# A change to a kernel

A Trainium2 kernel in raw Bass. Each change is traced through the code before it is run; then its result is given, and at the end why.

## The inputs

From the reference program:

~~~python
D_MODEL = 1024
BATCH = 1
SEQ = 256
DEPTH = 1
CTX_LEN = 256
GRID_W = 64
GLA_HEADS = 4
GLA_DK = 128
GLA_DV = 256
GLA_RANK = 16
GLA_TAU = 16.0
GLA_CHUNK = 64
GLA_QK = GLA_HEADS * GLA_DK
GLA_V = GLA_HEADS * GLA_DV
RET_HEADS = 4
RET_DK = 128
RET_DV = 256
RET_CHUNK = 128
RET_QK = RET_HEADS * RET_DK
RET_V = RET_HEADS * RET_DV
ROPE_BASE = 10000.0
N_GROUPS = 4
EXPERTS_PER_GROUP = 8
N_EXPERTS = N_GROUPS * EXPERTS_PER_GROUP
TOP_K = 2
EXPERT_FF = 256
MOE_BLOCK = 128
NORM_EPS = 1e-6
IN_SPLITS = (GLA_QK, GLA_QK, GLA_V, GLA_V, GLA_RANK, GLA_RANK,
             RET_QK, RET_QK, RET_V, RET_V, D_MODEL, D_MODEL)
IN_WIDTH = sum(IN_SPLITS)
HEAD_DIM = 64
ROPE_THETA = 10000.0
EPS = 1e-6
ATTN_SCALE = HEAD_DIM ** -0.5
Q_BLOCK = 128
DSA_HEADS = 8
DSA_Q_RANK = 256
DSA_KV_RANK = 128
IDX_HEADS = 8
IDX_DIM = 64
IDX_SCALE = IDX_HEADS ** -0.5 * IDX_DIM ** -0.5
DSA_TOPK_MAX = 256
NSA_HEADS = 8
NSA_KV_HEADS = 2
NSA_GROUP = NSA_HEADS // NSA_KV_HEADS
CMP_BLOCK = 32
def setup_inputs(seed=0):
    out = dict(first_inputs(seed))
    for name, value in second_inputs(seed + 1).items():
        if name != "x":
            out[name + "_2"] = value
    return out
def setup_inputs(seed=0):
    import zlib
    import numpy as np
    out = dict(_drawn_inputs(seed))
    spreads = {}
    factors = {'b_router_group': 8.0,
     'b_router_expert': 2.759,
     'norm1_g_2': 2.772,
     'dsa_cq_g_2': 3.261,
     'dsa_ckv_g_2': 8.0,
     'idx_k_ln_g_2': 3.867,
     'idx_k_ln_b_2': 4.706,
     'dsa_qn_g_2': 8.0,
     'dsa_kn_g_2': 8.0,
     'nsa_cmp_pe_2': 8.0,
     'nsa_qn_g_2': 8.0,
     'nsa_kn_g_2': 8.0,
     'norm2_g_2': 8.0,
     'mem_norm_g_2': 8.0,
     'xq_norm_g_2': 8.0,
     'xk_norm_g_2': 8.0,
     'norm3_g_2': 9.602}
    for name, (base, spread) in spreads.items():
        noise = np.random.default_rng([zlib.crc32(name.encode()), seed]).standard_normal(out[name].shape)
        drawn = base * np.exp(spread * noise) if base else spread * noise
        out[name] = __import__('jax').numpy.asarray(drawn.astype(out[name].dtype))
    for name, factor in factors.items():
        out[name] = (out[name] * factor).astype(out[name].dtype)
    return out
~~~

## The kernel

This version passes the check below. Parts that the changes do not touch are left out, as marked.

~~~python
import numpy as np
import concourse.bass as bass
from concourse import mybir
from contextlib import ExitStack
F32 = mybir.dt.float32
U32 = mybir.dt.uint32
ALU = mybir.AluOpType
ACT = mybir.ActivationFunctionType
AX = mybir.AxisListType
P = 128
L = 256
NT = L // P
D = 1024
KD = D // P
HEADS, DK, DV = 4, 128, 256
RANK = 16
TAU = 16.0
EPS = 1e-6
GROUPS, PER_GROUP = 4, 8
# ... lines 20 to 25 stand in the diff
TOPK = 64
NCMP = 15
IDX_SCALE = 8 ** -0.5 * 64 ** -0.5
KV0 = 968
XH, XD = 4, 128
FF2 = 4096
TW = 2048
TC = TW // KD
RING = 6
NB = 4
def const_layout():
    sizes = [("ident", P), ("perm", P), ("upper", P), ("ones", P), ("lower", P), ("after", P),
             ("before", P), ("decay", HEADS * 2 * L), ("qdec", 2 * HEADS * L), ("kdec", 16),
             ("cosf", L), ("sinf", L), ("cos2", 64), ("sin2", 64), ("cosc", 32), ("sinc", 32),
             ("causal", 384), ("cmask", 30), ("tie4", 4), ("tie32", 32), ("slots", 64)]
    at, where = 0, {}
# ... lines 42 to 45 left out
def constants():
    where, n = const_layout()
    c = np.zeros((P, n), np.float32)
    def put(name, a):
        at, m = where[name]
# ... lines 51 to 104 left out
def offsets(table):
    at, where = 0, {}
# ... lines 107 to 110 left out
PROJ = ("gk0", "gk1", "gv0", "gv1")
TURNS = (2, 3, 7, 8, 4, 5, 6, 0, 1)
def plan():
    sums, freed = [], []
# ... lines 115 to 144 left out
    for i in range(8):
# ... lines 146 to 149 left out
        if i >= 4:
            sums.append(f"ad{i - 4}")
            freed.extend([("sum", len(sums))] * 4)
    sums.extend(["g1a", "g1b", "mod2"])
    sums.extend(f"ot{k}" for k in range(8))
    sums.extend(["g2a", "g2b"])
    for j in range(4):
        tile(f"bg{j}")
        tile(f"br{j}")
    for j in range(4):
        tile(f"wo{j}")
# ... lines 161 to 167 stand in the diff
        tile(f"pj{j}")
    sums.extend(["kb", "cT0", "cT1"])
    tile("qd0", "qd1", "qi0", "qi1")
    sums.append("kvd")
    tile("ck0", "ck1")
# ... lines 173 to 191 left out
SUMS, FREED, MOE_AT, MOE_SUMS = plan()
NO = {name: n for n, name in enumerate(SUMS)}
def program(nc, stream, cdram, coldram, rowdram, biasdram, x, ctxt, cvec, wlr_d, wr_d, mem, wukv_d, out):
# ... lines 195 to 198 left out
    with st:
        def sb(name, shape):
            return st.enter_context(nc.sbuf_tensor(name, shape, F32))
        def sem(name):
            return st.enter_context(nc.semaphore(name))
        ring = sb("ring", [P, RING, TW])
# ... lines 205 to 207 left out
        hTl = sb("hTl", [P, KD * L])
        hTc = sb("hTc", [P, KD * L])
# ... lines 210 to 213 left out
        mod2 = sb("mod2", [P, 16])
# ... lines 215 to 226 left out
        over_i = st.enter_context(nc.sbuf_tensor("over_i", [P, 1], mybir.dt.int32))
# ... lines 228 to 234 left out
        def C(name):
            at, n = where[name]
            return consts[:, at:at + n]
# ... lines 238 to 243 left out
        def region(at, *dims):
            n = int(np.prod(dims))
            v = arena[:, at:at + n]
            names = "abcd"[:len(dims)]
            if len(dims) == 1:
                return v
            return v.rearrange("p (%s) -> p %s" % (" ".join(names), " ".join(names)),
                               **{names[k]: dims[k] for k in range(1, len(dims))})
        ident, ones = C("ident"), C("ones")
        hl = hTl[:, :].rearrange("p (k t) -> p k t", k=KD)
        hc = hTc[:, :].rearrange("p (k t) -> p k t", k=KD)
        QK, V, ST, FA, LC, LL, CX, SC, GT = 0, 4096, 8192, 12288, 14336, 16384, 18432, 24576, 25600
# ... lines 256 to 266 left out
        kd_g, kd_r = region(FA, 2, NT, 512), region(LC, 2, NT, 512)
        fac = [region(FA, 2048), region(LC, 2048)]
        gkc, gvc = region(CX, NT, 512), region(CX + 1024, NT, 1024)
        rkc, rvc = region(CX + 3072, NT, 512), region(CX + 4096, NT, 1024)
        mT = region(CX, 16, L)
        og = [hTc[:, :].rearrange("p (h v) -> p h v", h=8), region(CX + 4096, 8, DV)]
        scT = [region(SC, 512), region(SC + 512, 512)]
        gate = [region(GT, NT, DV), region(GT + 512, NT, DV)]
        oT = region(QK, 16, L)
        g1bc, g2bc = region(V, D), region(V + 1024, D)
        ada2 = region(LL, 4 * TC)
        tmp = [region(V + 3072, 512), region(V + 3584, 512)]
        yT = region(ST, KD, L)
        hlat = region(ST + 2048, NT, D)
# ... lines 281 to 294 stand in the diff
        e1 = region(rout + 96, NT, 32)
        oh1 = region(rout + 160, NT, 32)
        oh2 = region(rout + 224, NT, 32)
        oh = region(rout + 288, NT, 32)
        r2 = [region(rout + 352 + 2 * k, NT) for k in range(12)]
        memx = hTc[:, :].rearrange("p (i d) -> p i d", i=NT)
# ... lines 301 to 305 left out
        h1T = region(FA, KD, L)
        PC = 1792
        p2 = region(LC, NT, PC)
        R = region(17920, NT, 36, HD)
# ... lines 310 to 346 left out
        bank = [st.enter_context(nc.psum_tensor(f"bank{k}", [P, 512], F32)) for k in range(8)]
        X, Y = bank[4], bank[5]
        O = [bank[6], bank[7]]
        acc = bank[4:8]
        tile_loaded = [sem(f"tile_loaded{k}") for k in range(RING)]
        tables_in, consts_in, x_in, out_done = sem("tables_in"), sem("consts_in"), sem("x_in"), sem("out_done")
        cv_in, cols_in, small_in = sem("cv_in"), sem("cols_in"), sem("small_in")
        rows_in, reload_in, bias_in, nfin_in = sem("rows_in"), sem("reload_in"), sem("bias_in"), sem("nfin_in")
        sum_ready, sum_taken = sem("sum_ready"), sem("sum_taken")
        ada_ready, rows_ready, adaT_ready, mod_ready = sem("ada_ready"), sem("rows_ready"), sem("adaT_ready"), sem("mod_ready")
        sc_ready = sem("sc_ready")
        squares, means, roots, normed = sem("squares"), sem("means"), sem("roots"), sem("normed")
        lr_ones, rows_zero = sem("lr_ones"), sem("rows_zero")
        la_ready, ctxk_ready = sem("la_ready"), sem("ctxk_ready")
        factors, scores, scores_taken, values, values_taken = (
            sem("factors"), sem("scores"), sem("scores_taken"), sem("values"), sem("values_taken"))
        head_var, head_root, og_ready = sem("head_var"), sem("head_root"), sem("og_ready")
        gbc_ready, mod2_ready, y_done, res_done = sem("gbc_ready"), sem("mod2_ready"), sem("y_done"), sem("res_done")
        rt_sub, rt_exp, rt_dv, rt_ev = sem("rt_sub"), sem("rt_exp"), sem("rt_dv"), sem("rt_ev")
        oh_ready, over_ready, acc_open = sem("oh_ready"), sem("over_ready"), sem("acc_open")
        class Round:
            def __init__(self, tag):
                self.g_done, self.u_done = sem(tag + "gates_done"), sem(tag + "ups_done")
                self.xg_ready, self.xg_taken = sem(tag + "gathered"), sem(tag + "gathered_taken")
                self.t_ready, self.t_taken = sem(tag + "turned"), sem(tag + "turned_taken")
                self.y_ready, self.y_taken = sem(tag + "downs_done"), sem(tag + "downs_taken")
                self.p_ready, self.pw_ready = sem(tag + "places"), sem(tag + "weighted")
# ... lines 374 to 382 stand in the diff
        heads_ready, cT_ready, bl_ready = sem("heads_ready"), sem("cT_ready"), sem("bl_ready")
        idx_q_ready, pool_step = sem("idx_q_ready"), sem("pool_step")
        kc_ready, gates_ready = sem("kc_ready"), sem("gates_ready")
        idx_ready, idx_relu, idx_taken = sem("idx_ready"), sem("idx_relu"), sem("idx_taken")
        cs_ready, cs_sub, cs_exp = sem("cs_ready"), sem("cs_sub"), sem("cs_exp")
        s_ready, s_max, probs, pt_ready, pt_taken, av_done = (
            sem("s_ready"), sem("s_max"), sem("probs"), sem("pt_ready"), sem("pt_taken"), sem("av_done"))
        o_read, o_taken, x1_done = sem("o_read"), sem("o_taken"), sem("x1_done")
        kx_ready, qx_ready, ox_ready = sem("kx_ready"), sem("qx_ready"), sem("ox_ready")
        tile0_done = sem("tile0_done")
        ff_ready, ffo_done, x_final = sem("ff_ready"), sem("ffo_done"), sem("x_final")
        act_step, dve_step = sem("act_step"), sem("dve_step")
        block = st.enter_context(nc.Block())
        @block.sync
        def _(sp):
            def load(t):
                if t >= RING:
# ... lines 400 to 432 stand in the diff
                sp.dma_start(out[0, P * i:P * i + P, :], hlat[:, i, :]).then_inc(out_done, 16)
            sp.wait_ge(out_done, 16 * NT)
        @block.gpsimd
        def _(pool):
            pool.dma_start(rows[:, :], rowdram.partition_broadcast(P)).then_inc(rows_in, 16)
            pool.memset(ada_rows, 0.0).then_inc(rows_zero, 1)
            pool.wait_ge(sum_ready, NO["fac3"] + 1)
# ... lines 440 to 447 left out
            for i in range(NT):
                src, dst = R[:, i, 16:24, :], R2[:, i, 16:24, :]
# ... lines 450 to 452 left out
                for half, (u, v, op) in enumerate(((x1, x2, ALU.subtract), (x2, x1, ALU.add))):
# ... lines 454 to 457 left out
                    pool.tensor_tensor(dst[:, :, 32 * half:32 * half + 32], pt1, pt2, op).then_inc(pool_step, 1)
# ... lines 459 to 461 left out
        def _(act):
# ... lines 463 to 472 left out
            def take(name):
                assert NO[name] == taken.n, (name, SUMS[taken.n])
                act.wait_ge(sum_ready, NO[name] + 1)
                return bank[NO[name] % NB]
            def copy(name, dst, func=ACT.Copy, scale=1.0, two=256):
                b = take(name)
                act.activation(dst, b[:, :].rearrange("p (a b) -> p a b", b=two), func, scale=scale).then_inc(sum_taken, 1)
                taken.one()
            def turn_scaled(name, dst, k, gain):
                b = take(name)
                for n in range(2):
                    act.activation(dst[:, 2 * k + n, :], b[:, 256 * n:256 * n + 256], ACT.Copy,
                                   scale=col(gain, 2 * k + n)).then_inc((act_step, sum_taken)[n], 1)
# ... lines 486 to 527 left out
            for k in range(KD):
                b = take(f"x{k}")
                act.activation(hc[:, k, :], b[:, 0:L], ACT.Identity, bias=mod1[:, 2 * k + 1:2 * k + 2],
                               scale=mod1[:, 16 + 2 * k + 1:16 + 2 * k + 2]).then_inc(act_step, 1)
                step.one()
                act.activation(hl[:, k, :], b[:, L:2 * L], ACT.Identity, bias=mod1[:, 2 * k:2 * k + 1],
                               scale=mod1[:, 16 + 2 * k:16 + 2 * k + 1]).then_inc(sum_taken, 1)
# ... lines 535 to 580 left out
            def decays(h):
# ... lines 582 to 595 left out
                for d in range(2):
                    for i in range(2):
                        act.activation(f[:, d, 128 * i:128 * i + 128], B[:, d, 128 * i:128 * i + 128], ACT.Exp,
                                       scale=-1.0 / TAU, bias=m[:, 0, d, i:i + 1]).then_inc(act_step, 1)
                        step.one()
                        act.activation(f[:, d, 256 + 128 * i:384 + 128 * i], B[:, d, 128 * i:128 * i + 128], ACT.Exp,
                                       scale=1.0 / TAU, bias=m[:, 1, d, i:i + 1]).then_inc(act_step, 1)
# ... lines 603 to 606 left out
                    act.activation(f[:, d, 768:896], B[:, d, far:far + 128], ACT.Exp,
                                   scale=-1.0 / TAU, bias=m[:, 0, d, 2:3]).then_inc(act_step, 1)
                    step.one()
                    last = act.activation(f[:, d, 896:1024], B[:, d, near:near + 128], ACT.Exp,
                                          scale=1.0 / TAU, bias=m[:, 1, d, 2:3])
# ... lines 612 to 643 left out
            for name in ("g1a", "g1b", "mod2"):
                b = take(name)
                if name == "mod2":
                    src = b[:, :].rearrange("p (s n g r) -> p s g n r", s=2, n=2, g=4)[:, :, :, :, 0]
                    dst = mod2[:, :].rearrange("p (s g n) -> p s g n", s=2, g=4)
# ... lines 649 to 656 left out
            for k in range(8):
                if k < 4:
                    b = take(f"ot{k}")
                    act.activation(oT[:, 2 * k, :], b[:, 0:256], ACT.Copy, scale=col("gla_norm", 0)).then_inc(act_step, 1)
                    step.one()
                    act.activation(oT[:, 2 * k + 1, :], b[:, 256:512], ACT.Copy, scale=col("gla_norm", 1)).then_inc(sum_taken, 1)
# ... lines 663 to 665 left out
            for q, name in enumerate(("g2a", "g2b")):
                act.wait_ge(gbc_ready, q + 1)
                b = take(name)
                act.activation(tmp[q], b[:, :], ACT.Copy).then_inc(sum_taken, 1)
# ... lines 670 to 672 left out
            for j in range(4):
                for br in ("bg", "br"):
                    if n >= 2:
                        act.wait_ge(y_done, n - 1)
                    copy(f"{br}{j}", tmp[n % 2].rearrange("p (a b) -> p a b", a=2))
                    n += 1
            for j in range(4):
                if j < 2:
                    act.wait_ge(y_done, 7 + j)
# ... lines 682 to 691 left out
            for k in range(4):
                b = take(f"h2{k}")
                act.activation(h2T[:, 2 * k, :], b[:, 0:256], ACT.Identity, bias=mod2[:, 2 * k:2 * k + 1],
                               scale=mod2[:, 8 + 2 * k:9 + 2 * k]).then_inc(act_step, 1)
                step.one()
                act.activation(h2T[:, 2 * k + 1, :], b[:, 256:512], ACT.Identity, bias=mod2[:, 2 * k + 1:2 * k + 2],
                               scale=mod2[:, 9 + 2 * k:10 + 2 * k]).then_inc(sum_taken, 1)
                taken.one()
            b = take("rt")
            act.activation(lg, b[:, 0:128].rearrange("p (a b) -> p a b", a=2)[:, :, 0:36], ACT.Copy).then_inc(sum_taken, 1)
            taken.one()
            preload(ACT.Exp)
            act.wait_ge(rt_sub, 1)
            act.activation(ge, ge, ACT.Exp).then_inc(rt_exp, 1)
# ... lines 706 to 733 stand in the diff
            over = act.value_load(over_i[0:1, 0:1], min_val=0, max_val=1)
            with act.If(over > 0):
                with act.Fori(0, L // CAP - 1) as r:
                    experts(more, r)
            def squares_as_ready(ready, first, per_tile):
# ... lines 739 to 763 left out
            for n in range(2):
                act.activation(cT[:, n, :], b[:, 256 * n:256 * n + 256], ACT.Copy,
                               scale=col("cq_g", n)).then_inc((act_step, sum_taken)[n], 1)
# ... lines 767 to 769 left out
            act.activation(cT[:, 2, :], b[:, 0:256], ACT.Copy, scale=col("ckv_g", 0)).then_inc(sum_taken, 1)
# ... lines 771 to 779 left out
            act.activation(R[:, :, 24, :], bv[:, :, 0:HD], ACT.Copy).then_inc(act_step, 1)
# ... lines 781 to 819 left out
            for n in range(3 * H2 + 3):
                if n < 3 * H2:
# ... lines 822 to 826 left out
                    for i, (a, z) in enumerate(((0, 128), (128, 384))):
                        act.activation(sS[n % 3][:, a:z], sS[n % 3][:, a:z], ACT.Exp,
                                       bias=smx[:, 2 * (n % 4) + i:2 * (n % 4) + i + 1],
# ... lines 830 to 867 left out
            for n in range(XH + 1):
                if n < XH:
                    act.wait_ge(s_max, 3 * H2 + n + 1)
                    for i in range(NT):
                        act.activation(xP[n % 2][:, 256 * i:256 * i + 256], bank[4 + n % 2][:, 256 * i:256 * i + 256], ACT.Exp,
                                       scale=XD ** -0.5, bias=smx[:, 2 * n + i:2 * n + i + 1],
# ... lines 874 to 902 left out
        def _(pe):
# ... lines 904 to 985 left out
            for i in range(4):
                for d in range(2):
# ... lines 988 to 990 left out
                    kind, j = PROJ[i][:2], PROJ[i][2]
# ... lines 992 to 1001 left out
            after, before = C("after"), C("before")
# ... lines 1003 to 1046 left out
            for i in range(8):
# ... lines 1048 to 1084 left out
                if i >= 4:
                    modulation(fresh(f"ad{i - 4}"), 0, 1).then_inc(sum_ready, 1)
            pe.wait_ge(sum_taken, NO["ad3"] + 1)
            def spread(name, b2, n0):
# ... lines 1089 to 1097 left out
                mm.then_inc(sum_ready, 1)
# ... lines 1099 to 1102 left out
            for k in range(8):
# ... lines 1104 to 1108 left out
                mm.then_inc(sum_ready, 1)
            spread("g2a", 3, 0)
            spread("g2b", 3, 2)
            pe.wait_ge(sum_taken, NO["ot7"] + 1)
# ... lines 1113 to 1115 left out
            pe.wait_ge(y_done, 8)
# ... lines 1117 to 1119 left out
            for k in range(4):
                b = fresh(f"h2{k}")
                for n in range(2):
                    for j in range(NT):
                        mm = pe.transpose(b[:, 256 * n + 128 * j:256 * n + 128 * j + 128],
                                          xn2[:, j, 256 * k + 128 * n:256 * k + 128 * n + 128], ident)
                mm.then_inc(sum_ready, 1)
            pe.wait_ge(sum_taken, NO["h23"] + 1)
            b = fresh("rt")
            wrv = wr[:, :].rearrange("p (k n) -> p k n", k=KD)
            for j in range(NT):
                for k in range(KD):
                    mm = pe.matmul(b[:, 64 * j:64 * j + 36], h2T[:, k, 128 * j:128 * j + 128], wrv[:, k, :],
                                   start=(k == 0), stop=(k == KD - 1))
# ... lines 1134 to 1219 stand in the diff
            pe.wait_ge(sum_taken, NO["p3"] + 1)
            for j in range(7):
                token_rows(f"pj{j}", tile(), h1T)
            pe.wait_ge(sum_taken, NO["pj6"] + 1)
            b = fresh("kb")
            for kv in range(2):
                for j in range(NT):
                    mm = pe.transpose(b[:, 256 * kv + 128 * j:256 * kv + 128 * j + 128],
                                      p2[:, j, KV0 + 128 * kv:KV0 + 128 * kv + 128], ident)
            mm.then_inc(sum_ready, 1)
            pe.wait_ge(cT_ready, 1)
            for name, tiles in (("cT0", (0, 1)), ("cT1", (2,))):
# ... lines 1232 to 1236 left out
                mm.then_inc(sum_ready, 1)
# ... lines 1238 to 1240 left out
            for q, name in enumerate(("qd", "qi")):
                for j in range(NT):
# ... lines 1243 to 1246 left out
                    mm.then_inc(sum_ready, 1)
# ... lines 1248 to 1250 left out
            mm.then_inc(sum_ready, 1)
            pe.wait_ge(bl_ready, 4)
            for kv, name in enumerate(("ck", "cv")):
                tile()
                w = ring[:, (t.n - 1) % RING, :].rearrange("p (l e) -> p l e", l=32)
                for g in range(2):
# ... lines 1257 to 1260 left out
                    mm.then_inc(sum_ready, 1)
# ... lines 1262 to 1289 left out
            for par in range(2):
                r = slice(64 * par, 64 * par + 64)
                for j in range(NT):
                    for hh in range(4):
                        h = 2 * hh + par
                        at = 64 * j + 16 * hh
# ... lines 1296 to 1313 left out
            def head(n):
                kind, h = divmod(n, H2)
                if kind < 2:
                    g = h // 4
                    at = KV0 + 256 * (kind + 1) + 128 + HD * g
# ... lines 1319 to 1321 left out
            for n in range(3 * H2 + 3):
                if n < 3 * H2:
                    q, k, half, _ = head(n)
# ... lines 1325 to 1338 left out
                if m >= 0:
# ... lines 1340 to 1345 left out
                    T = pT[m % 3]
# ... lines 1347 to 1426 left out
        def _(dve):
            step = Count()
            def W(ins):
                ins.then_inc(dve_step, 1)
                dve.wait_ge(dve_step, step.one())
# ... lines 1432 to 1659 left out
            dve.tensor_tensor(r2[5], r2[4], r2[3], ALU.subtract).then_inc(rt_dv, 1)
            dve.tensor_tensor(oh, oh1, oh2, ALU.add).then_inc(oh_ready, 1)
            dve.wait_ge(rt_exp, 1)
            S(dve.tensor_reduce(r2[7], ge, AX.X, ALU.add))
            dve.wait_ge(dve_step, step.one())
            dve.wait_ge(rt_ev, 1)
            S(dve.scalar_tensor_tensor(r2[8], r2[6], 1.0, r2[7], ALU.add, ALU.mult))
            dve.wait_ge(dve_step, step.one())
            S(dve.reciprocal(r2[9], r2[8]))
            dve.wait_ge(dve_step, step.one())
            S(dve.tensor_tensor(r2[10], r2[9], r2[6], ALU.mult))
            dve.wait_ge(dve_step, step.one())
            S(dve.tensor_tensor(oh1, oh1, b2(r2[9], 32), ALU.mult))
            step.one()
            S(dve.tensor_tensor(oh2, oh2, b2(r2[10], 32), ALU.mult))
            dve.wait_ge(dve_step, step.one())
# ... lines 1676 to 1721 stand in the diff
                dve.wait_ge(main.added, 1)
                dve.memset(sil, 0.0).then_inc(more.added, 1)
                with dve.Fori(0, L // CAP - 1) as r:
                    experts(more, r, False)
                dve.wait_ge(more.added, L // CAP)
            dve.wait_ge(main.added, 1)
            gated = [tmp[0], tmp[1], sil_hid, tmp[0]]
            for n in range(5):
                if n < 4:
                    if n == 3:
                        dve.wait_ge(moe_done, 1)
                    S(dve.tensor_tensor(gated[n], acc[n][:, :], g2bc[:, 512 * (n % 2):512 * (n % 2) + 512], ALU.mult))
# ... lines 1734 to 1746 left out
            for i in range(NT):
                dve.tensor_scalar(xn2[:, i, :], hlat[:, i, :], rs[:, i:i + 1], None, ALU.mult).then_inc(normed, 1)
# ... lines 1749 to 1846 left out
            for br in range(2):
                at = KV0 + 256 * (br + 1)
# ... lines 1849 to 1929 left out
            def finish(g):
                dve.wait_ge(o_read, g + 1)
                T = tm[g % 2].rearrange("p (i h e) -> p i h e", i=NT, h=4)
# ... lines 1933 to 1937 left out
                at = (512 if g < 4 else 0) + HD * h0
                for i in range(NT):
                    o = OA[:, i, at:at + 256].rearrange("p (h e) -> p h e", h=4)
                    rb = r[:, i, :].unsqueeze(2).broadcast_to([P, 4, HD])
                    if g < 4:
                        W(dve.tensor_tensor(T[:, i, :, :], T[:, i, :, :], rb, ALU.mult))
                        ins = dve.tensor_tensor(o, o, T[:, i, :, :], ALU.add)
                    else:
                        ins = dve.tensor_tensor(o, T[:, i, :, :], rb, ALU.mult)
# ... lines 1947 to 2024 left out
            for n in range(4):
# ... lines 2026 to 2028 left out
                dve.tensor_tensor(hs, hs, acc[n][:, :], ALU.add).then_inc(x_final, 1)
def column_tile(w, at, width=TC):
# ... lines 2031 to 2035 left out
def stream_of(a):
# ... lines 2037 to 2058 left out
    for i in range(PAIRS):
# ... lines 2060 to 2065 left out
    for kv in range(2):
        w = a["w_nsa_cmp_2"][0, kv].transpose(1, 0, 2).reshape(HD, TW)
        s.append(np.concatenate([w, w], 0))
    s += [column_tile(a["w_out_2"][0], 256 * j) for j in range(4)]
    s += [column_tile(a["w_xq_2"][0], 256 * j) for j in range(2)]
    for j in range(2):
# ... lines 2072 to 2078 stand in the diff
        return np.asarray(v).reshape(-1, P).T
    ba = a["b_ada"][0]
    cols = np.concatenate([cl(ba[0:1024]), cl(ba[1024:2048]), cl(a["norm_mix"][0]), cl(ba[3072:4096]),
                           cl(ba[4096:5120]), cl(a["norm_ffn"][0]), cl(a["gla_norm"][0]), cl(a["norm1_g_2"][0]),
                           cl(a["norm2_g_2"][0]), cl(a["mem_norm_g_2"][0]), cl(a["norm3_g_2"][0]),
                           cl(a["dsa_cq_g_2"][0]), cl(a["dsa_ckv_g_2"][0]), cl(a["xq_norm_g_2"][0]),
# ... lines 2085 to 2089 left out
    bias = np.concatenate([ba[2048:3072], ba[5120:6144], a["norm_final"]])
    cvec = np.stack([cl(a["c"][0]), cl(a["c_ctx"])], 2).reshape(P, KD * 2)
# ... lines 2092 to 2112 left out
~~~

## The check

Each version is built for the chip and then run in the instruction-level simulator with its race detector on. The run must end, and the outputs must be finite and agree with the reference within bounds. A version can fail by a data race, a semaphore race, a deadlock, NaN or inf, wrong values, a read of memory that it has not written, or a refusal by the build. The simulator fills memory that was never written with NaN and refuses most reads of bytes that still belong to an earlier tile.

## Change 1, to the kernel above

~~~diff
--- before.py
+++ after.py
@@ -20,6 +20,9 @@
 EXPERTS, FF = 32, 256
 PAIRS = EXPERTS // 2
 CAP = 64
+CT = CAP // NT
+QUADS = PAIRS // 2
+MOE_RING = 3 * EXPERTS // 2
 BIG = 1e30
 HD = 64
 H2 = 8
@@ -161,7 +164,7 @@
     sums.extend(f"h2{k}" for k in range(4))
     sums.extend(["rt", "rank"])
     moe_at, moe_sums = len(freed), len(sums)
-    for i in range(PAIRS):
+    for i in range(1, PAIRS, 2):
         freed.extend([("g", i + 1)] * 2 + [("u", i + 1)] * 2 + [("y", 2 * i + 2)] * 2)
     sums.extend(f"p{k}" for k in range(4))
     for j in range(7):
@@ -281,14 +284,15 @@
         xn2 = region(QK, NT, D)
         rout = QK + 2048
         h2T = region(FA, KD, L)
-        Pm, Pw = region(LC, NT, 2 * CAP), region(LC + 256, NT, 2 * CAP)
+        Pm, Pw = region(LC, NT, 4 * CT), region(LC + 256, 4 * CAP)
         sil, hid = region(LC + 512, FF), region(LC + 768, FF)
         sil_hid = region(LC + 512, 512)
-        hT_PT = region(LC + 1024, 512)
-        xgs = region(LC + 1536, KD, 2 * CAP)
+        hT_PT = region(LC + 1024, 384)
+        xgs = [region(ST, KD, 4 * CAP), region(FA, KD, 4 * CAP)]
         ysb = region(LC + 2560, D)
         pos, cw = region(LC + 3584, NT, 36), region(LC + 3712, NT, 36)
-        rank = region(LC + 3840, 3, 64)
+        rank = region(LC + 3840, 2, NT, 32)
+        spare = [hTl[:, :], hTc[:, :], region(SC, TW), region(CX, TW), region(CX + TW, TW), region(CX + 2 * TW, TW)]
         lg = region(rout, NT, 36)
         ge = region(rout + 80, NT, 4)
         sel = region(rout + 88, NT, 4)
@@ -374,9 +378,11 @@
                 self.sil_ready, self.hid_ready = sem(tag + "silus"), sem(tag + "hidden")
                 self.added = sem(tag + "added")
         main, more = Round("moe_"), Round("more_")
-        main.ahead, more.ahead = 0, 1
+        main.ahead, more.ahead = 0, 2
         moved = sem("moved")
+        spare_loaded = [sem(f"spare_loaded{k}") for k in range(RING)]
         more_loaded = [sem(f"more_loaded{k}") for k in range(RING)]
+        more_spare = [sem(f"more_spare{k}") for k in range(RING)]
         moe_done, x2_ready = sem("moe_done"), sem("x2_ready")
         mem_in = sem("mem_in")
         head_ms, head_rt = sem("head_ms"), sem("head_rt")
@@ -400,33 +406,58 @@
                     kind, n = FREED[t - RING]
                     sp.wait_ge({"sum": sum_ready, "ada": ada_ready, "g": main.g_done, "u": main.u_done,
                                 "y": main.y_ready, "ffo": ffo_done}[kind], n)
-                sp.dma_start(ring[:, t % RING, :], stream[t]).then_inc(tile_loaded[t % RING], 16)
+                at = t if t < MOE_AT + MOE_RING else t + MOE_RING
+                sp.dma_start(ring[:, t % RING, :], stream[at]).then_inc(tile_loaded[t % RING], 16)
+            def load_spare(s):
+                sp.dma_start(spare[s], stream[MOE_AT + s]).then_inc(spare_loaded[s], 16)
             sp.dma_start(memx, mem.rearrange("b (i p) d -> p (b i) d", p=P)).then_inc(mem_in, 16)
-            for t in range(MOE_AT + RING):
+            branches = MOE_AT - 12
+            for t in range(MOE_AT):
                 load(t)
-            with sp.Fori(1, PAIRS) as i:
-                for s in range(RING):
-                    if s < 4:
-                        sp.wait_ge((main.g_done, main.u_done)[s // 2], i)
-                    else:
-                        sp.wait_ge(main.y_ready, i * 2)
-                    p = (MOE_AT + s) % RING
-                    sp.dma_start(ring[:, p, :], stream[i * RING + (MOE_AT + s)]).then_inc(tile_loaded[p], 16)
+                if t == branches + 1:
+                    sp.wait_ge(sum_ready, NO["m7"] + 1)
+                    load_spare(0)
+                if t == branches + 5:
+                    sp.wait_ge(sum_ready, NO["ot7"] + 1)
+                    load_spare(1)
+                    sp.wait_ge(values_taken, 8)
+                    load_spare(2)
+            sp.wait_ge(y_done, 8)
+            for s in range(3, RING):
+                load_spare(s)
+            for s in range(RING):
+                kind, n = FREED[MOE_AT + s - RING]
+                assert kind == "sum"
+                sp.wait_ge(sum_ready, n)
+                p = (MOE_AT + s) % RING
+                sp.dma_start(ring[:, p, :], stream[MOE_AT + RING + s]).then_inc(tile_loaded[p], 16)
+            with sp.Fori(1, QUADS) as q:
+                for h in range(2):
+                    for s in range(RING):
+                        if s < 4:
+                            sp.wait_ge((main.g_done, main.u_done)[s // 2], q * 2 + (h - 1))
+                        else:
+                            sp.wait_ge(main.y_ready, q * 4 + (2 * h - 2))
+                        p = (MOE_AT + s) % RING
+                        dst, landed = ((spare[s], spare_loaded[s]), (ring[:, p, :], tile_loaded[p]))[h]
+                        sp.dma_start(dst, stream[q * (2 * RING) + (MOE_AT + RING * h + s)]).then_inc(landed, 16)
             sp.wait_ge(over_ready, 1)
             over = sp.value_load(over_i[0:1, 0:1], min_val=0, max_val=1)
             with sp.If(over > 0):
                 sp.wait_ge(main.y_ready, 2 * PAIRS)
                 with sp.Fori(0, L // CAP - 1) as r:
-                    with sp.Fori(0, PAIRS) as i:
-                        for s in range(RING):
-                            if s < 4:
-                                sp.wait_ge((more.g_done, more.u_done)[s // 2], r * PAIRS + (i + 1))
-                            else:
-                                sp.wait_ge(more.y_ready, r * (2 * PAIRS) + (i * 2 + 2))
-                            p = (MOE_AT + s) % RING
-                            sp.dma_start(ring[:, p, :], stream[i * RING + (MOE_AT + s)]).then_inc(more_loaded[p], 16)
-                sp.wait_ge(more.y_ready, 2 * PAIRS * (L // CAP - 1) + 2)
-            for t in range(MOE_AT + 3 * EXPERTS, len(FREED)):
+                    with sp.Fori(0, QUADS) as q:
+                        for h in range(2):
+                            for s in range(RING):
+                                if s < 4:
+                                    sp.wait_ge((more.g_done, more.u_done)[s // 2], r * PAIRS + (q * 2 + (h + 1)))
+                                else:
+                                    sp.wait_ge(more.y_ready, r * (2 * PAIRS) + (q * 4 + (2 * h + 2)))
+                                p = (MOE_AT + s) % RING
+                                dst, landed = ((spare[s], more_spare[s]), (ring[:, p, :], more_loaded[p]))[h]
+                                sp.dma_start(dst, stream[q * (2 * RING) + (MOE_AT + RING * h + s)]).then_inc(landed, 16)
+                sp.wait_ge(more.y_ready, 2 * PAIRS * (L // CAP - 1) + 4)
+            for t in range(MOE_AT + MOE_RING, len(FREED)):
                 load(t)
             for i in range(NT):
                 sp.wait_ge(x_final, 2 * i + 2)
@@ -706,28 +737,33 @@
             act.wait_ge(rt_dv, 1)
             act.activation(r2[6], r2[5], ACT.Exp).then_inc(rt_ev, 1)
             b = take("rank")
-            act.activation(rank, b[:, 0:192].rearrange("p (a b) -> p a b", a=3), ACT.Copy).then_inc(sum_taken, 1)
+            act.activation(rank, b[:, 0:128].rearrange("p (a j e) -> p a j e", a=2, j=NT), ACT.Copy).then_inc(sum_taken, 1)
             taken.one()
             assert taken.n == MOE_SUMS
             def experts(R, r):
-                def gathered(half, n):
+                def gathered(q, fill, n):
                     act.wait_ge(R.xg_ready, n)
-                    for q in range(4):
-                        k = 4 * half + q
-                        ins = act.activation(xgs[:, k, :], bank[1 + half][:, 128 * q:128 * q + 128], ACT.Identity,
-                                             bias=mod2[:, k:k + 1], scale=mod2[:, 8 + k:9 + k])
-                        if q == 3:
+                    b = bank[1 + fill % 2]
+                    for m in range(2):
+                        k = 2 * fill + m
+                        ins = act.activation(xgs[q][:, k, :].rearrange("p (e j c) -> p j e c", e=4, j=NT),
+                                             b[:, 256 * m:256 * m + 256].rearrange("p (j e c) -> p j e c", e=4, j=NT),
+                                             ACT.Identity, bias=mod2[:, k:k + 1], scale=mod2[:, 8 + k:9 + k])
+                        if m == 1:
                             ins.then_inc(R.xg_taken, 1)
-                gathered(0, r * (2 * PAIRS + 2) + 1)
-                gathered(1, r * (2 * PAIRS + 2) + 2)
-                with act.Fori(0, PAIRS) as i:
-                    act.wait_ge(R.u_done, r * PAIRS + (i + (1 + R.ahead)))
-                    act.wait_ge(R.hid_ready, r * (PAIRS + 1) + (i + 1))
-                    act.activation(sil, bank[0][:, 0:FF], ACT.Silu).then_inc(R.sil_ready, 1)
-                    gathered(0, r * (2 * PAIRS + 2) + (i * 2 + 3))
-                    act.wait_ge(R.t_ready, r * PAIRS + (i + 1))
-                    act.activation(hT_PT, bank[3][:, :], ACT.Copy).then_inc(R.t_taken, 1)
-                    gathered(1, r * (2 * PAIRS + 2) + (i * 2 + 4))
+                fills = 2 * PAIRS + 4
+                for f in range(4):
+                    gathered(0, f, r * fills + (f + 1))
+                with act.Fori(0, QUADS // 2) as i:
+                    for n in range(4):
+                        q, h = divmod(n, 2)
+                        act.wait_ge(R.u_done, r * PAIRS + (i * 4 + (n + 1 + R.ahead)))
+                        act.wait_ge(R.hid_ready, r * (PAIRS + 1) + (i * 4 + (n + 1)))
+                        act.activation(sil, bank[0][:, 0:FF], ACT.Silu).then_inc(R.sil_ready, 1)
+                        gathered(1 - q, 2 * h, r * fills + (i * 8 + (2 * n + 5)))
+                        act.wait_ge(R.t_ready, r * PAIRS + (i * 4 + (n + 1)))
+                        act.activation(hT_PT, bank[3][:, 0:384], ACT.Copy).then_inc(R.t_taken, 1)
+                        gathered(1 - q, 2 * h + 1, r * fills + (i * 8 + (2 * n + 6)))
             preload(ACT.Silu)
             experts(main, 0)
             act.wait_ge(over_ready, 1)
@@ -1134,86 +1170,91 @@
             mm.then_inc(sum_ready, 1)
             pe.wait_ge(oh_ready, 1)
             b = fresh("rank")
-            before = C("before")
-            pe.matmul(b[:, 0:32], before, oh[:, 0, :], start=True, stop=True)
-            pe.matmul(b[:, 64:96], ones, oh[:, 0, :], start=True, stop=False)
-            pe.matmul(b[:, 64:96], before, oh[:, 1, :], start=False, stop=True)
-            pe.matmul(b[:, 128:160], ones, oh[:, 0, :], start=True, stop=False)
-            pe.matmul(b[:, 128:160], ones, oh[:, 1, :], start=False, stop=True)
-            pe.matmul(b[:, 32:64], before, ident[:, 0:32], start=True, stop=True)
-            pe.matmul(b[:, 96:128], before, ident[:, 0:32], start=True, stop=True)
-            pe.matmul(b[:, 160:192], before, ident[:, 0:32], start=True, stop=True).then_inc(sum_ready, 1)
+            both = oh.rearrange("p j e -> p (j e)")
+            pe.matmul(b[:, 0:64], C("before"), both, start=True, stop=True)
+            pe.matmul(b[:, 64:128], ones, both, start=True, stop=True).then_inc(sum_ready, 1)
             assert t.n == MOE_AT and done.n == MOE_SUMS
             pe.wait_ge(sum_taken, MOE_SUMS)
-            def experts(R, r, loaded, base):
-                def gather(half):
-                    for q in range(4):
+            def experts(R, r, ring_sem, spare_sem, base):
+                def gather(fill):
+                    for m in range(2):
+                        k = 2 * fill + m
                         for j in range(NT):
-                            k = 4 * half + q
-                            mm = pe.matmul(bank[1 + half][:, 128 * q:128 * q + 128], xn2[:, j, 128 * k:128 * k + 128],
-                                           Pm[:, j, :], start=(j == 0), stop=(j == NT - 1))
+                            at = 256 * m + 128 * j
+                            mm = pe.matmul(bank[1 + fill % 2][:, at:at + 128], xn2[:, j, 128 * k:128 * k + 128],
+                                           Pm[:, j, :], start=True, stop=True)
                     mm.then_inc(R.xg_ready, 1)
                 def scatter():
-                    for j in range(NT):
-                        for n in range(2):
-                            mm = pe.matmul(acc[2 * j + n][:, :], hT_PT[:, 256 + 128 * j:384 + 128 * j],
-                                           ysb[:, 512 * n:512 * n + 512], start=False, stop=False, skip_group_check=True)
+                    for turn_ in range(2):
+                        for g in range(4):
+                            e, j = divmod(g, 2)
+                            n = e ^ turn_
+                            rows_g = slice(CT * g, CT * g + CT)
+                            mm = pe.matmul(acc[2 * j + n][:, :], hT_PT[rows_g, 256:384], ysb[rows_g, 512 * n:512 * n + 512],
+                                           start=False, stop=False, skip_group_check=True)
                     return mm
-                pe.wait_ge(R.p_ready, r * (PAIRS + 1) + 1)
-                gather(0)
-                gather(1)
-                with pe.Fori(0, PAIRS) as i:
-                    def weights(s):
-                        p = (MOE_AT + s) % RING
-                        pe.wait_ge(loaded[p], r * (16 * PAIRS) + (i * 16 + base(s)))
-                        return ring[:, p, :]
-                    pe.wait_ge(R.xg_taken, r * (2 * PAIRS + 2) + (i * 2 + 2))
-                    pe.wait_ge(R.hid_ready, r * (PAIRS + 1) + (i + 1))
-                    for a, done_a in enumerate((R.g_done, R.u_done)):
-                        w = [weights(2 * a + e).rearrange("p (k n) -> p k n", k=KD) for e in range(2)]
-                        for k in range(KD):
-                            for e in range(2):
-                                mm = pe.matmul(bank[0][CAP * e:CAP * e + CAP, FF * a:FF * a + FF],
-                                               xgs[:, k, CAP * e:CAP * e + CAP], w[e][:, k, :],
-                                               start=(k == 0), stop=(k == KD - 1), skip_group_check=True)
-                        mm.then_inc(done_a, 1)
-                    pe.wait_ge(R.p_ready, r * (PAIRS + 1) + (i + 2))
-                    pe.wait_ge(R.y_taken, r * (2 * PAIRS + 2) + (i * 2 + 2))
-                    gather(0)
-                    scatter()
-                    pe.wait_ge(R.hid_ready, r * (PAIRS + 1) + (i + 2))
-                    pe.wait_ge(R.pw_ready, r * PAIRS + (i + 1))
-                    for f in range(2):
-                        pe.transpose(bank[3][:, 128 * f:128 * f + 128], hid[:, 128 * f:128 * f + 128], ident)
-                    for j in range(NT):
-                        mm = pe.transpose(bank[3][:, 256 + 128 * j:384 + 128 * j], Pw[:, j, :], ident)
-                    mm.then_inc(R.t_ready, 1)
-                    gather(1)
-                    pe.wait_ge(R.t_taken, r * PAIRS + (i + 1))
-                    wd = [weights(4 + e).rearrange("p (k n) -> p k n", k=2) for e in range(2)]
-                    for n in range(2):
-                        pe.wait_ge(R.xg_taken, r * (2 * PAIRS + 2) + (i * 2 + (3 + n)))
-                        for k in range(2):
-                            for e in range(2):
-                                mm = pe.matmul(bank[1 + n][CAP * e:CAP * e + CAP, :],
-                                               hT_PT[:, 128 * k + CAP * e:128 * k + CAP * e + CAP],
-                                               wd[e][:, k, 512 * n:512 * n + 512], start=(k == 0), stop=(k == 1),
-                                               skip_group_check=True)
-                        mm.then_inc(R.y_ready, 1)
+                fills = 2 * PAIRS + 4
+                pe.wait_ge(R.p_ready, r * (QUADS + 1) + 1)
+                for f in range(4):
+                    if f >= 2:
+                        pe.wait_ge(R.xg_taken, r * fills + (f - 1))
+                    gather(f)
+                with pe.Fori(0, QUADS // 2) as i:
+                    for n in range(4):
+                        q, h = divmod(n, 2)
+                        def weights(s):
+                            if h == 0:
+                                pe.wait_ge(spare_sem[s], r * (16 * QUADS) + (i * 32 + (16 * q + 16)))
+                                return spare[s]
+                            p = (MOE_AT + s) % RING
+                            pe.wait_ge(ring_sem[p], r * (16 * QUADS) + (i * 32 + (16 * q + base(s))))
+                            return ring[:, p, :]
+                        pe.wait_ge(R.xg_taken, r * fills + (i * 8 + (4 * q + 4)))
+                        pe.wait_ge(R.hid_ready, r * (PAIRS + 1) + (i * 4 + (n + 1)))
+                        for a, done_a in enumerate((R.g_done, R.u_done)):
+                            w = [weights(2 * a + e).rearrange("p (k n) -> p k n", k=KD) for e in range(2)]
+                            for k in range(KD):
+                                for e in range(2):
+                                    at = CAP * (2 * h + e)
+                                    mm = pe.matmul(bank[0][CAP * e:CAP * e + CAP, FF * a:FF * a + FF],
+                                                   xgs[q][:, k, at:at + CAP], w[e][:, k, :],
+                                                   start=(k == 0), stop=(k == KD - 1), skip_group_check=True)
+                            mm.then_inc(done_a, 1)
+                        pe.wait_ge(R.p_ready, r * (QUADS + 1) + (i * 2 + (q + 2)))
+                        pe.wait_ge(R.y_taken, r * (2 * PAIRS + 2) + (i * 8 + (2 * n + 2)))
+                        gather(2 * h)
+                        scatter()
+                        pe.wait_ge(R.hid_ready, r * (PAIRS + 1) + (i * 4 + (n + 2)))
+                        pe.wait_ge(R.pw_ready, r * QUADS + (i * 2 + (q + 1)))
+                        for f in range(2):
+                            pe.transpose(bank[3][:, 128 * f:128 * f + 128], hid[:, 128 * f:128 * f + 128], ident)
+                        pe.transpose(bank[3][:, 256:384], Pw[:, 128 * h:128 * h + 128], ident).then_inc(R.t_ready, 1)
+                        gather(2 * h + 1)
+                        pe.wait_ge(R.t_taken, r * PAIRS + (i * 4 + (n + 1)))
+                        wd = [weights(4 + e).rearrange("p (k n) -> p k n", k=2) for e in range(2)]
+                        for m in range(2):
+                            pe.wait_ge(R.xg_taken, r * fills + (i * 8 + (2 * n + 5 + m)))
+                            for k in range(2):
+                                for e in range(2):
+                                    mm = pe.matmul(bank[1 + m][CAP * e:CAP * e + CAP, :],
+                                                   hT_PT[:, 128 * k + CAP * e:128 * k + CAP * e + CAP],
+                                                   wd[e][:, k, 512 * m:512 * m + 512], start=(k == 0), stop=(k == 1),
+                                                   skip_group_check=True)
+                            mm.then_inc(R.y_ready, 1)
                 pe.wait_ge(R.y_taken, r * (2 * PAIRS + 2) + (2 * PAIRS + 2))
                 scatter().then_inc(R.added, 1)
             pe.wait_ge(acc_open, 1)
             for n in range(4):
                 pe.matmul(acc[n][:, :], hT_PT[:, 0:128], consts[:, 0:512], start=True, stop=False, skip_group_check=True)
-            experts(main, 0, tile_loaded, lambda s: 16 * ((MOE_AT + s) // RING + 1))
+            experts(main, 0, tile_loaded, spare_loaded, lambda s: 16 * ((MOE_AT + s) // RING + 1))
             pe.wait_ge(over_ready, 1)
             over = pe.value_load(over_i[0:1, 0:1], min_val=0, max_val=1)
             with pe.If(over > 0):
-                for s_ in (more.g_done, more.u_done, more.y_ready, more.y_ready):
+                for s_ in (more.g_done, more.u_done, more.y_ready, more.y_ready) * 2:
                     pe.matmul(bank[3][0:1, 0:2], ident[:, 0:1], ident[:, 0:2], start=True, stop=True).then_inc(s_, 1)
                 with pe.Fori(0, L // CAP - 1) as r:
-                    experts(more, r, more_loaded, lambda s: 16)
-            t.n += 3 * EXPERTS
+                    experts(more, r, more_loaded, more_spare, lambda s: 16)
+            t.n += MOE_RING
             pe.wait_ge(normed, 10)
             for k in range(4):
                 turn(f"p{k}", xn2, k)
@@ -1676,46 +1717,49 @@
             W(dve.memset(region(LC + 3584, 256), -1.0))
             W(dve.tensor_tensor(cw[:, :, 0:32], oh1, oh2, ALU.add))
             dve.wait_ge(sum_taken, NO["rank"] + 1)
-            W(dve.scalar_tensor_tensor(pos[:, :, 0:32], rank[:, 0:2, 0:32], 1.0, oh, ALU.add, ALU.mult))
+            W(dve.scalar_tensor_tensor(pos[:, :, 0:32], rank[:, 0, :, :], 1.0, oh, ALU.add, ALU.mult))
             W(dve.tensor_scalar(pos[:, :, 0:32], pos[:, :, 0:32], -1.0, None, ALU.add))
-            W(dve.tensor_reduce(r2[11][:, 0:1], rank[:, 2, 0:32], AX.X, ALU.max))
-            dve.tensor_scalar(over_i[:, :], r2[11][:, 0:1], float(CAP), None, ALU.is_gt).then_inc(over_ready, 1)
-            slots = C("slots").unsqueeze(1).broadcast_to([P, 2, CAP])
+            W(dve.tensor_reduce(r2[11][:, 0:1], rank[:, 1, :, :].rearrange("p j e -> p (j e)"), AX.X, ALU.max))
+            dve.tensor_scalar(over_i[:, :], r2[11][:, 0:1], float(CT), None, ALU.is_gt).then_inc(over_ready, 1)
+            slots = C("slots")[:, 0:CT].unsqueeze(1).broadcast_to([P, 4, CT])
             def experts(R, r, first):
                 def per_expert(v, j, e):
-                    return v[:, j, bass.ds(e, 2)].unsqueeze(2).broadcast_to([P, 2, CAP])
+                    return v[:, j, bass.ds(e, 4)].unsqueeze(2).broadcast_to([P, 4, CT])
+                def of_tile(j):
+                    return Pm[:, j, :].rearrange("p (e c) -> p e c", e=4)
                 def places(e, n):
                     for j in range(NT):
-                        ins = dve.tensor_tensor(Pm[:, j, :].rearrange("p (e c) -> p e c", e=2), per_expert(pos, j, e),
-                                                slots, ALU.is_equal)
+                        ins = dve.tensor_tensor(of_tile(j), per_expert(pos, j, e), slots, ALU.is_equal)
                         if j == 1:
                             ins.then_inc(R.p_ready, 1)
                             dve.wait_ge(R.p_ready, n)
                 if not first:
                     dve.wait_ge(R.added, r + 1)
-                    dve.tensor_scalar(pos, pos, -float(CAP), None, ALU.add).then_inc(moved, 1)
+                    dve.tensor_scalar(pos, pos, -float(CT), None, ALU.add).then_inc(moved, 1)
                     dve.wait_ge(moved, r + 1)
                 dve.memset(hT_PT, 0.0).then_inc(R.y_taken, 1)
                 dve.memset(ysb, 0.0).then_inc(R.y_taken, 1)
-                places(0, r * (PAIRS + 1) + 1)
+                places(0, r * (QUADS + 1) + 1)
                 if first:
                     dve.memset(hid, 0.0).then_inc(acc_open, 1)
                 dve.memset(sil, 0.0).then_inc(R.hid_ready, 1)
-                with dve.Fori(0, PAIRS) as i:
-                    for j in range(NT):
-                        ins = dve.tensor_tensor(Pw[:, j, :].rearrange("p (e c) -> p e c", e=2),
-                                                Pm[:, j, :].rearrange("p (e c) -> p e c", e=2), per_expert(cw, j, i * 2),
-                                                ALU.mult)
-                    ins.then_inc(R.pw_ready, 1)
-                    dve.wait_ge(R.pw_ready, r * PAIRS + (i + 1))
-                    dve.wait_ge(R.xg_taken, r * (2 * PAIRS + 2) + (i * 2 + 2))
-                    places(i * 2 + 2, r * (PAIRS + 1) + (i + 2))
-                    dve.wait_ge(R.u_done, r * PAIRS + (i + (1 + R.ahead)))
-                    dve.wait_ge(R.sil_ready, r * PAIRS + (i + 1))
-                    dve.tensor_tensor(hid, sil, bank[0][:, FF:2 * FF], ALU.mult).then_inc(R.hid_ready, 1)
-                    for n in range(2):
-                        dve.wait_ge(R.y_ready, r * (2 * PAIRS) + (i * 2 + (n + 1 + 2 * R.ahead)))
-                        dve.tensor_copy(ysb[:, 512 * n:512 * n + 512], bank[1 + n][:, :]).then_inc(R.y_taken, 1)
+                with dve.Fori(0, QUADS // 2) as i:
+                    for n in range(4):
+                        q, h = divmod(n, 2)
+                        if h == 0:
+                            for j in range(NT):
+                                ins = dve.tensor_tensor(Pw.rearrange("p (e j c) -> p j e c", e=4, j=NT)[:, j, :, :],
+                                                        of_tile(j), per_expert(cw, j, i * 8 + 4 * q), ALU.mult)
+                            ins.then_inc(R.pw_ready, 1)
+                            dve.wait_ge(R.pw_ready, r * QUADS + (i * 2 + (q + 1)))
+                            dve.wait_ge(R.xg_taken, r * (2 * PAIRS + 4) + (i * 8 + (4 * q + 4)))
+                            places(i * 8 + (4 * q + 4), r * (QUADS + 1) + (i * 2 + (q + 2)))
+                        dve.wait_ge(R.u_done, r * PAIRS + (i * 4 + (n + 1 + R.ahead)))
+                        dve.wait_ge(R.sil_ready, r * PAIRS + (i * 4 + (n + 1)))
+                        dve.tensor_tensor(hid, sil, bank[0][:, FF:2 * FF], ALU.mult).then_inc(R.hid_ready, 1)
+                        for m in range(2):
+                            dve.wait_ge(R.y_ready, r * (2 * PAIRS) + (i * 8 + (2 * n + m + 1 + 2 * R.ahead)))
+                            dve.tensor_copy(ysb[:, 512 * m:512 * m + 512], bank[1 + m][:, :]).then_inc(R.y_taken, 1)
             experts(main, 0, True)
             over = dve.value_load(over_i[0:1, 0:1], min_val=0, max_val=1)
             with dve.If(over > 0):
@@ -2072,7 +2116,7 @@
         s.append(a["w_xo_2"][0][:, 512 * j:512 * j + 512].reshape(4, P, 512).transpose(1, 0, 2).reshape(P, TW))
     s += [column_tile(a["w_ff_in_2"][0], 256 * j) for j in range(16)]
     s += [row_tile(a["w_ff_out_2"][0], 256 * j) for j in range(16)]
-    assert len(s) == len(FREED)
+    assert len(s) == len(FREED) + MOE_RING
     return np.stack(s)
 def layouts(a):
     def cl(v):
~~~

### Trace

1. Hunks in order.
- Constants: `CT`=32, `QUADS`=8, `MOE_RING`=48.
- `plan`: only odd pairs add six `freed` entries.
- Regions: `Pm`, `Pw`, `hT_PT` (384), two `xgs` at ST and FA, a smaller `rank`, six `spare` buffers.
- Semaphores: `spare_loaded`, `more_spare`; `more.ahead`=2.
- SP: spare loads, ring preload, quad loops, tail indices.
- ACT: `rank` copy, four fills per quad.
- PE: two rank matmuls, per-tile gathers, a 32-row scatter, quad waits.
- DVE: per-tile positions, overflow test, quad `places` and `Pw`.
- Stream assertion: `+ MOE_RING`.

2. Do the stream numbers still match? `range(1, PAIRS, 2)` gives 8 trips of 6, so 48 = `MOE_RING`. Tiles at or beyond `MOE_AT + 48` read `t + 48`, which is the old index after 96 MoE tiles. The last trip, i=15, records g 16, u 16, y 32, the final main counts. 48 is a multiple of 6, so slots keep their phase, and `t.n += MOE_RING` agrees.

3. Sizes. `xgs[0]` is 8192..10240 and `hlat` starts at 10240. `xgs[1]` is 12288..14336, exactly up to LC. `hT_PT` ends at LC+1408, before `ysb` at LC+2560. `rank` ends at LC+3968, under CX = LC+4096. Spares 3 to 5 cover 18432..24576, and spare 2 covers 24576..26624, the end of the gate buffers. No live MoE buffers overlap.

4. Are the spare bytes free when loaded?
- `hTl` waits for `m7`; what m7 reads is left out, though by position it looks like the last product from `hl`.
- `hTc` held `og[0]`; `ot7` ready means the transposes have completed.
- SC/GT follows `ot7` and `values_taken` 8. The code that increments the latter is left out.
- CX holds `mT` and `og[1]`; `y_done` 8 follows all eight gated products, as far as the printed waits show.

The old `h2T` is overwritten only after an `xg_ready`, which PE issues behind the router matmuls; `yT` at ST likewise precedes it.

5. Can SP block itself there? After `load(branches + 1)` it waits for `m7`, whose sum precedes the bg/br sums. `ot7` is also earlier than bg0. `y_done` 8 needs the eight bg/br tiles, all loaded by then. The preload checks that FREED of the last six tiles is `sum`. No cycle appears.

6. SP reload, q=1: h=0 waits g 1 and y 2 (pair 0 finished), h=1 waits g 2 and y 4. At q=7, h=0 waits g 13 and y 26 (pair 12); h=1 waits g 14 and y 28. PE waits spare 16(Q+1), or `base + 16Q` on the ring. Each reload follows PE's wait for its predecessor, so two transfers never share an unfinished count.

7. Fill counts. Prologue: fills 0 and 1 go to banks 1 and 2; fill 2 waits taken 1, fill 3 waits taken 2. Pair 0 waits taken 4. It produces fills 5 and 6, pair 1 produces 7 and 8, and pair 2 (q=1) waits i*8+8 = 8. The last pair, i=3 n=3, produces 35 and 36 = `fills`. ACT waits 2n+5 and 2n+6, and the down matmuls wait 2n+5+m before overwriting banks 1 and 2. All agree.

8. Is `xgs[1-q]` still being read when ACT writes it? ACT first waits `u_done` for the current pair; PE completes matmuls in order, so the previous quad's reads are over. `Pm` changes only after taken 4Q+4, when every gather for quad Q has completed. `p_ready` is 1+8=9 per round, matching `QUADS + 1`; the PE wait 2i+q+2 ends at 9.

9. `Pw` is rewritten at h=0. DVE has by then waited for the previous pair's `y_ready`, and PE issued those matmuls after `t_taken`, hence after the transposes. `hT_PT` is rewritten after `t_ready`, behind the scatter. `ysb` is rewritten after `y_ready`, also behind it. Bank 0 is protected by `hid_ready`, and `sil_ready` keeps ACT and DVE apart on it.

10. Layout. Gather output at 256m+128j is (m, j, e, c), and ACT permutes it to (e, j, c). Expert rows are therefore 64e+32j+c. `Pw` is (e j c), so transposed group g=2e+j starts at row 32g, with the tokens of tile j in its columns. Scatter reads the same `rows_g` of `ysb`, and the two turns cover n=0 and n=1 for each (e, j). The product is the intended sum.

11. Scatter legality: row starts 0, 32, 64, 96 with 32 rows are legal. Bank order is acc 0,2,1,3,1,3,0,2. The Trainium skill's PSUM page warns that different row tiles may not write one bank at the same time. Here group 2 writes acc[1] in turn 0, then group 0 writes it in turn 1, two instructions later. Group 0 cannot begin until its own first matmul leaves the row group, about when group 2 is ending; starts are a few ns apart. A short overlap at the boundary is conceivable on silicon. No semaphore separates the two; only TensorE program order does, and starts and ends are in order. This remains an open risk rather than a proven conflict.

12. Ranks: `before` over 64 columns counts inside each tile, and `ones` gives each tile's total. All 128 copied columns are written. Overflow is total above 32; four rounds of 32 cover 128 tokens. `places` reaches column 32 at the end, and columns 32..35 hold -1, so nothing matches.

13. Overflow semaphores: eight dummy matmuls leave g 2, u 2, y 4. SP's first spare waits g 1, y 2; its first ring tile waits g 2, y 4. In round r the previous user's count is r*16+2q+h+1, as written. The final wait is 96+4=100, the total. ACT and DVE add `ahead` 2 on `u_done`, and DVE adds 4 on `y_ready`. `y_taken` stays 34 per round.

14. Operands: the ACT views have three free dims on both sides, and the DVE ones are [P,4,32] throughout. `q * 2 + (h - 1)` puts a negative constant in a register expression, which looks ordinary. Twelve more semaphores fit the likely count; the full total is not printed.

15. Counts, layouts and reuse all close. The riskiest new access is the scatter's different row tiles into one accumulator bank, held only by `n = e ^ turn_` and TensorE's in-order completion. Next is the spare reuse of `hTl`, closed by `sp.wait_ge(sum_ready, NO["m7"] + 1)` if m7 is its last reader. The forecast is a pass, with a bank conflict or data race as the main alternative.

Verdict before the run: it passes the check (chance of passing: 74 in 100).

### Result

The version failed with a data race.

~~~text
PsumBankConflict: PSUM bank conflict (core 0): PE WRITE(bank5) and the earlier PE WRITE(bank5) both use PSUM bank 5, partitions 0-31, and nothing orders them: the earlier instruction is PE instruction #1527 and engine PE is only synchronized with PE instructions through #1488. PSUM collision: two Tensor Engine matmuls from different row tiles (stationary operands at SBUF partitions 64 and 0, tiling mode 32x128) write the same PSUM bank quadrant (partitions 0-127 and 0-127) without ordering. The PE array runs different row tiles of one tiling mode concurrently; on trn2 this is NRT error 1004 (PSUM_COLLISION) at 4 or more fp32 columns per matmul and silently wrong sums at 1-2 columns.
Prior Instruction I-3628 :  PE Matmult out=[dt.float32@bank5_set:[[512, 128], [1, 512]]] in=[dt.float32@arena_set+1721344:[[26624, 32], [1, 512]], dt.float32@arena_set+1719552:[[26624, 32], [1, 128]]] start_tensor_calc=False stop_tensor_calc=False tile_size=(32, 128) tile_position=(64, 0) 
Current Instruction I-3630 :  PE Matmult out=[dt.float32@bank5_set:[[512, 128], [1, 512]]] in=[dt.float32@arena_set+17408:[[26624, 32], [1, 512]], dt.float32@arena_set+15616:[[26624, 32], [1, 128]]] start_tensor_calc=False stop_tensor_calc=False tile_size=(32, 128) tile_position=(0, 0) 
~~~

## Trying a fix

Step 11 found it: `bank5` is `acc[1]`, written by group 2 (row tile 64, I-3628, #1527) and then by group 0 (row tile 0, I-3630). PE is synchronized only through #1488. Each bank takes one group per turn, so one completion wait between the turns supplies the missing order.

~~~diff
--- before.py
+++ after.py
@@ -378,4 +378,5 @@
                 self.sil_ready, self.hid_ready = sem(tag + "silus"), sem(tag + "hidden")
                 self.added = sem(tag + "added")
+                self.turn_done = sem(tag + "turn_done")
         main, more = Round("moe_"), Round("more_")
         main.ahead, more.ahead = 0, 2
@@ -1185,6 +1186,9 @@
                                            Pm[:, j, :], start=True, stop=True)
                     mm.then_inc(R.xg_ready, 1)
-                def scatter():
+                def scatter(count):
                     for turn_ in range(2):
+                        if turn_ == 1:
+                            mm.then_inc(R.turn_done, 1)
+                            pe.wait_ge(R.turn_done, count)
                         for g in range(4):
                             e, j = divmod(g, 2)
@@ -1224,5 +1228,5 @@
                         pe.wait_ge(R.y_taken, r * (2 * PAIRS + 2) + (i * 8 + (2 * n + 2)))
                         gather(2 * h)
-                        scatter()
+                        scatter(r * (PAIRS + 1) + (i * 4 + (n + 1)))
                         pe.wait_ge(R.hid_ready, r * (PAIRS + 1) + (i * 4 + (n + 2)))
                         pe.wait_ge(R.pw_ready, r * QUADS + (i * 2 + (q + 1)))
@@ -1243,5 +1247,5 @@
                             mm.then_inc(R.y_ready, 1)
                 pe.wait_ge(R.y_taken, r * (2 * PAIRS + 2) + (2 * PAIRS + 2))
-                scatter().then_inc(R.added, 1)
+                scatter(r * (PAIRS + 1) + (PAIRS + 1)).then_inc(R.added, 1)
             pe.wait_ge(acc_open, 1)
             for n in range(4):
~~~

The last matmul of turn 0 signals completion, and matmuls complete in order, so turn 1 meets idle banks. Successive scatters are already separated by the `t_taken` wait, and rounds by `added`. Counts run to 17 per round, 16 pairs plus the closing scatter, with a separate semaphore for `main` and `more`. Two more semaphores should fit. The remaining risk is a second fault in later quads or in the reuse of the spare buffers, which the stop at the first scatters could hide. Chance of passing: 80 in 100.

The patched version passed the check.

The pass confirms that the wait between the turns gives the check the missing order, and that no second fault stopped this run; whether the overflow rounds ran is not shown, and the patched version was not run on a chip. It cures the fault: turn 1 starts only after group 3 of turn 0 completes. The 32-row scatter stays. Given up is the overlap of row tiles across the turns.

## Why change 1 failed

The deciding rule is in the message and in the Trainium skill's PSUM page: different row tiles may not write one bank quadrant at the same time, and software must order them. Before the change, `hT_PT[:, 256 + 128 * j:384 + 128 * j]` and `ysb` entered with all 128 rows, so the scatter put no two row tiles on one accumulator bank.

A chip is exposed too. These matmuls are 512 columns wide, and the PSUM page measured error 1004 at four or more. How far this particular pair overlaps was not run.

The trace in hindsight. Step 11 reached the right lines and even the right pair: "group 2 writes acc[1] in turn 0, then group 0 writes it in turn 1, two instructions later". It then let "starts and ends are in order" leave this "an open risk rather than a proven conflict". Ordered starts and ends do not prevent overlap: the skill's TensorE page shows row tiles starting about 4 ns apart and running together.

The argument that group 0 waits for its own row group to free is no ordering either: it estimates an end time "about when group 2 is ending". The printed `rows_g`, the listed bank order and the absence of a wait inside `scatter()` were enough to forecast the failure.

Step 15 repeated the error by naming in-order completion as what holds the access. The patched version uses that same in-order completion soundly, because PE also waits for it: the increment on group 3 then covers the whole of turn 0. The run showed no second fault.

To carry over. When a contraction is split into row tiles, list the row start and PSUM bank of each matmul in issue order. Two different row tiles of one tiling mode on one bank quadrant need a real wait or an explicit drain between them; TensorE's in-order start and completion is neither.
